# A change to a kernel

A Trainium2 kernel in raw Bass. Each change is traced through the code before it is run; then its result is given, and at the end why.

## The inputs

From the reference program:

~~~python
D_MODEL = 1024
BATCH = 1
SEQ = 256
DEPTH = 2
MEM_LEN = 256
EPS = 1e-6
D_FF = 2816
CONV_WIDTH = 3
CONV_CH = D_MODEL // 2
SWA_HEADS = 8
SWA_KV_HEADS = 2
SWA_HEAD_DIM = 64
WINDOW = 128
MOBA_HEADS = 8
MOBA_KV_HEADS = 4
MOBA_HEAD_DIM = D_MODEL // MOBA_HEADS
MOBA_BLOCK = 256
MOBA_TOPK = 3
MOBA_Q_CHUNK = 16
REL_BUCKETS = 32
REL_MAX_DIST = 128
REL_HEADS = SWA_HEADS
XA_HEADS = 4
XA_HEAD_DIM = 128
XA_W = XA_HEADS * XA_HEAD_DIM
N_EVEN = (DEPTH + 1) // 2
N_ODD = DEPTH // 2
SWA_Q_W = SWA_HEADS * SWA_HEAD_DIM
SWA_KV_W = SWA_KV_HEADS * SWA_HEAD_DIM
EVEN_IN = 3 * CONV_CH + SWA_Q_W + 2 * SWA_KV_W
EVEN_MIX = CONV_CH + SWA_Q_W
MOBA_Q_W = MOBA_HEADS * MOBA_HEAD_DIM
MOBA_KV_W = MOBA_KV_HEADS * MOBA_HEAD_DIM
ODD_IN = MOBA_Q_W + 2 * MOBA_KV_W
DEPTH_2 = 1
CHUNK = 64
D_PLE = 256
D_CONV = 512
CONV_WIDTH_2 = 31
N_HEADS_GLA = 4
D_GLA_K = 256
D_GLA_V = 512
HEAD_K = D_GLA_K // N_HEADS_GLA
HEAD_V = D_GLA_V // N_HEADS_GLA
GATE_RANK = 16
GATE_TAU = 16.0
def setup_inputs(seed=0):
    out = dict(first_inputs(seed))
    for name, value in second_inputs(seed + 1).items():
        if name != "x":
            out[name + "_2"] = value
    return out
def setup_inputs(seed=0):
    import zlib
    import numpy as np
    out = dict(_drawn_inputs(seed))
    spreads = {}
    factors = {'ffn1_norm': 3.516,
     'ev_sinks': 4.247,
     'xa_norm': 8.0,
     'mem_norm': 8.0,
     'ffn2_norm': 5.214,
     'conv_b_2': 3.878,
     'conv_ln_g_2': 3.096,
     'conv_ln_b_2': 8.0,
     'gate_b_2': 3.905,
     'gla_norm_2': 3.432,
     'ffn2_norm_2': 3.567,
     'ple_norm_2': 7.155}
    for name, (base, spread) in spreads.items():
        noise = np.random.default_rng([zlib.crc32(name.encode()), seed]).standard_normal(out[name].shape)
        drawn = base * np.exp(spread * noise) if base else spread * noise
        out[name] = __import__('jax').numpy.asarray(drawn.astype(out[name].dtype))
    for name, factor in factors.items():
        out[name] = (out[name] * factor).astype(out[name].dtype)
    return out
~~~

## The kernel

This version passes the check below. Parts that the changes do not touch are left out, as marked.

~~~python
from contextlib import ExitStack
import numpy as np
import concourse.bass as bass
from concourse import mybir
P = 128
T = 256
NT = T // P
D = 1024
KD = D // P
FF = 2816
# ... lines 11 to 20 stand in the diff
RAW = 3
SPL = 6
LEAD = SPL - 1
# ... lines 24 to 34 left out
AX = mybir.AxisListType
VECTORS, COL_OF, _at = [], {}, 0
# ... lines 37 to 42 left out
    COL_OF[_name] = _at
# ... lines 44 to 59 left out
    def next(self, name, n=1):
        self.seen[name] += n
        self.eng.wait_ge(self.sems[name], self.seen[name])
    def skip(self, name, n):
        self.seen[name] += n
def build(nc, a, out):
    units = []
    def col_unit(w, c0):
        units.append((COLS, w.rearrange("(k p) f -> p k f", p=P)[:, :, c0:c0 + UC]))
# ... lines 69 to 82 left out
    def cols_of(w, c0, n):
        for c in range(c0, c0 + n, UC):
            col_unit(w, c)
# ... lines 86 to 88 left out
    for l in range(2):
        ffn(a["ffn1_w_gate"][l], a["ffn1_w_up"][l], a["ffn1_w_down"][l])
        if l == 0:
            w = a["ev_w_in"][0]
# ... lines 93 to 100 stand in the diff
            cols_of(a["xa_w_q"][l], 0, 512)
# ... lines 102 to 110 stand in the diff
    ffn(w[:, 0:FF], w[:, FF:2 * FF], a["ffn1_w_out_2"][0])
# ... lines 112 to 127 left out
    for u, (kind, _) in enumerate(units):
        in_slot[u % RAW] += 32 if kind == PAIRED else 16
        landed.append(in_slot[u % RAW])
    with ExitStack() as ctx:
# ... lines 132 to 139 left out
        yT_hi = sb("yT_hi", [P, KD, T], F32R)
        yT_lo = sb("yT_lo", [P, KD, T], F32R)
# ... lines 142 to 146 left out
        bias = sb("bias", [P, 8, T])
# ... lines 148 to 152 left out
        scale_row = sb("scale_row", [P, T])
        small = sb("small", [P, 256])
# ... lines 155 to 157 left out
        spread = sb("spread", [8, 384])
# ... lines 159 to 164 stand in the diff
        sink, neg_sink = small[:, 8:16], small[:, 16:24]
        neg_max, top = small[:, 24:48], small[:, 48:72]
# ... lines 167 to 175 left out
        probT = arena[:, 3072:6144].rearrange("p (g c) -> p g c", c=512)
# ... lines 177 to 180 left out
        q_sb = arena[:, 6144:8192].rearrange("p (h t) -> p h t", t=T)
        k_sb = arena[:, 8192:9216].rearrange("p (h t) -> p h t", t=T)
        v_sb = arena[:, 9216:10240].rearrange("p (t d) -> p t d", t=NT)
        mem_k = arena[:, 10240:11264].rearrange("p (h t) -> p h t", t=T)
        mem_v = arena[:, 11264:12288].rearrange("p (t d) -> p t d", t=NT)
        col_rows = arena[:, 2176:2432].rearrange("p (a c) -> p a c", a=2)
        swa_k, swa_v = k_sb[:, 0, :], arena[:, 9216:9472].rearrange("p (t d) -> p t d", t=NT)
        conv_c = arena[:, 7168:8192].rearrange("p (n c) -> p n c", n=2)
        conv_u = arena[:, 8448:8960]
        conv_v = arena[:, 9472:9988].rearrange("p (n c) -> p n c", n=2)
# ... lines 191 to 223 left out
        names = """vectors_loaded first_gains_loaded first_gains_psum x_loaded x1_loaded first_half_loaded mem_loaded table_loaded sinks_loaded gain_loaded rank_loaded
            p_loaded gla_gain_loaded spread_stored spread_shifted bias_loaded out_stored
            pool_const spread_ready bias_masked gla_const rank_zero tap_diags
            vectors_psum cols_ready
# ... lines 228 to 234 stand in the diff
        sem = {n: ctx.enter_context(nc.semaphore(n)) for n in names}
        raw_ready = [ctx.enter_context(nc.semaphore(f"raw_ready{i}")) for i in range(RAW)]
        block = ctx.enter_context(nc.Block())
        def d_bank(t, n):
            return bank[:, 4 + 2 * t + n, :]
        def raw_half(v):
            kind = units[v // 2][0]
            slot = raw[:, (v // 2) % RAW, :]
            hi, lo = w_hi[:, v % SPL, :], w_lo[:, v % SPL, :]
            if kind == ROWS:
                return slot[:, (v % 2) * HALF:(v % 2 + 1) * HALF], hi, lo
            if kind == COLS:
                src = slot.rearrange("p (k f) -> p k f", k=KD)[:, :, (v % 2) * P:(v % 2 + 1) * P]
                return src, *(m.rearrange("p (k f) -> p k f", k=KD) for m in (hi, lo))
            if kind == PAIRED:
                src = slot.rearrange("p (h k i d) -> p i k h d", k=KD, h=2, i=2)[:, v % 2]
# ... lines 251 to 319 left out
        def _(pool):
# ... lines 321 to 343 left out
            pool.dma_start(bias[:, :, :], by_distance).then_inc(sem["bias_loaded"], 16)
            pool.wait_ge(sem["bias_loaded"], 16)
            pool.affine_select(out=bias[:, :, :], in_=bias[:, :, :], compare_op=ALU.is_gt, fill=MASKED, base=0,
# ... lines 347 to 353 stand in the diff
            pool.wait_ge(sem["max_ready"], 6)
            pool.dma_start(bias[:, :, :], by_distance).then_inc(sem["bias_loaded"], 16)
            pool.wait_ge(sem["half_done"], 2 * ffns[3][0])
# ... lines 357 to 371 left out
            for tile in range(DVE_TILES, 4):
                hi, lo = (memT_hi, memT_lo) if tile == 2 else (yT_hi, yT_lo)
                for m, first, n in ((hi, 0, 16), (lo, 16, CONV_TAPS - 16)):
                    m = m[:, :, :].rearrange("p k t -> p (k t)").bitcast(F32)
                    with pool.Fori(0, n) as j:
# ... lines 377 to 383 stand in the diff
                pool.tensor_tensor(m, m, scale_row[:, None, :].to_broadcast([P, 2, T]), ALU.mult)\
                    .then_inc(sem["scaled"], 1)
        N_GLA_CONST = 5 + 2 + 3
        @block.scalar
        def _(act):
            c = Counter(act, sem)
            v_next = [0]
            def split(i=None, v=None):
# ... lines 392 to 397 left out
                elif v % 2 == 0 or v == 1:
                    need = landed[v // 2]
                    act.wait_ge(raw_ready[slot], need if i is None else need + 16 * LOOP_HALVES // 2 // RAW * i)
                if v >= SPL:
                    need = v - SPL + 1
                    act.wait_ge(sem["half_done"], need if i is None else need + LOOP_HALVES * i)
# ... lines 404 to 407 left out
            def splits(n):
                for _ in range(n):
                    split()
# ... lines 411 to 430 left out
            def norm(gain, loaded=False):
                if loaded:
                    xT_his(gain, xT_hi)
                    mean_square(0)
                    mean_square(1)
                    return
                c.next("residual", 2)
                mean_square(0)
                xT_his(gain, xT_hi, ks=range(4))
                c.next("residual", 2)
                mean_square(1)
                xT_his(gain, xT_hi, ks=range(4, KD))
                split()
# ... lines 444 to 450 left out
                    act.wait_ge(sem["half_done"], plus(g_half + 2, LOOP_HALVES))
                    act.activation(gate_part[:, :, :], bank[:, 0:2, T:2 * T], ACT.Copy).then_inc(sem["gate_part_ready"], 1)
                def up_low():
                    act.wait_ge(sem["half_done"], plus(g_half + 4, LOOP_HALVES))
# ... lines 455 to 501 left out
            def evac(n, dst, b, func=ACT.Copy, src=None):
                act.wait_ge(sem["half_done"], n)
                src = bank[:, b, :] if src is None else src
                act.activation(dst, src, func).then_inc(sem["nat_sb"], 1)
            def evac_nat(n, dst, b, func=ACT.Copy):
                act.wait_ge(sem["half_done"], n)
                for t in range(NT):
                    last = act.activation(dst[:, t, :], halves(bank[:, b, :])[:, t, :], func, scale=rstd[:, t:t + 1])
# ... lines 510 to 523 stand in the diff
                        last = act.activation(sink_e[:, 4 * g:4 * g + nh], sink_in[:, 4 * g:4 * g + nh], ACT.Exp)
                    last.then_inc(sem["exp_ready"], 1)
                    yield g
            def probT_copies(groups, which):
# ... lines 528 to 534 stand in the diff
                    c.next("out_psum")
                    d, s = dst(n)
                    act.activation(d, s, ACT.Copy).then_inc(sem["y_hi_ready"], 1)
# ... lines 538 to 545 left out
            splits(LEAD - 1)
            memory_squares()
# ... lines 548 to 565 stand in the diff
            splits(2)
            next(soft)
            act.wait_ge(sem["conv_v_ready"], 1)
# ... lines 569 to 573 left out
            next(soft)
# ... lines 575 to 630 stand in the diff
# ... lines 631 to 642 left out
            act.activation(g_l, g_l, ACT.Exp).then_inc(sem["act_step"], 1)
            c.next("act_step")
            act.activation(g_l, g_l, ACT.Ln, bias=1.0).then_inc(sem["act_step"], 1)
# ... lines 646 to 658 left out
                act.wait_ge(sem["proj_sb"], PROJ_BEFORE_2 + 4 + n)
                m = sig_b[:, 2 * n:2 * n + 2, :]
                act.activation(m, m, ACT.Sigmoid).then_inc(sem["nat_sb"], 1)
# ... lines 662 to 692 left out
                act.activation(yT_hi[:, pair, :], conv_acc[:, pair, :], ACT.Copy).then_inc(sem["y_hi_ready"], 1)
# ... lines 694 to 716 left out
            act.wait_ge(sem["half_done"], n_half)
# ... lines 718 to 728 left out
        def _(dve):
            c = Counter(dve, sem)
            v_next = [0]
            def link(ins, name="dve_step"):
                ins.then_inc(sem[name], 1)
                c.next(name)
            def split(i=None, v=None):
                v = v_next[0] if v is None else v
                if v >= n_half:
                    return
                dve.wait_ge(sem["hi_ready"], v + 1 if i is None else v + 1 + LOOP_HALVES * i)
                src, hi, lo = raw_half(v)
                dve.tensor_tensor(lo, src, hi.bitcast(F32), ALU.subtract).then_inc(sem["lo_ready"], 1)
                if i is None:
                    v_next[0] += 1
            def splits(n):
                for _ in range(n):
                    split()
# ... lines 747 to 763 left out
            def xT_los(gain, hi, lo, by_bank=False, ks=range(KD)):
                for k in ks:
                    if by_bank:
                        if k % 2 == 0:
                            c.next("xT_hi_ready")
                        src = bank[:, 4 + k // 2, (k % 2) * T:(k % 2 + 1) * T]
                    else:
                        c.next("xT_hi_ready")
                        src = bank[:, k, 0:T]
                    last = dve.scalar_tensor_tensor(lo[:, k, :], src, gain_of(gain, k),
# ... lines 774 to 780 stand in the diff
                    xT_los(gain, xT_hi, xT_lo, ks=range(4))
                    dve.wait_ge(sem["half_done"], n_done)
                    residual_part(1, 1, scale)
# ... lines 784 to 791 stand in the diff
                last.then_inc(sem["diag_ready"], 1)
# ... lines 793 to 804 left out
            def scale_copy(b):
                c.next("scale_psum")
                link(dve.tensor_copy(scale_row[:, :], bank[:, b, 0:T]), "scale_ready")
            def scaled(n, dst, b):
                dve.wait_ge(sem["half_done"], n)
                dve.tensor_tensor(dst, halves(bank[:, b, :]), scale_row[:, None, :].to_broadcast([P, 2, T]), ALU.mult)\
                    .then_inc(sem["proj_sb"], 1)
# ... lines 812 to 877 left out
            def ffn(late=False):
# ... lines 879 to 892 left out
# ... lines 893 to 918 stand in the diff
                for g, (t, heads, nk) in enumerate(groups):
                    c.next("exp_ready")
# ... lines 921 to 928 left out
                    last.then_inc(sem["probs_ready"], 1)
                    yield g
            def probT_copies(groups, which):
# ... lines 932 to 938 stand in the diff
                    lo, src, hi = dst(n)
                    dve.tensor_tensor(lo, src, hi.bitcast(F32), ALU.subtract).then_inc(sem["y_lo_ready"], 1)
# ... lines 941 to 952 left out
# ... lines 953 to 962 stand in the diff
            dve.wait_ge(sem["sinks_loaded"], 16)
# ... lines 964 to 984 stand in the diff
                    ch = 2 * n + i
                    link(dve.tensor_scalar(y[:, i, :], conv_v[:, i, 0:T], cols[:, w + ch:w + ch + 1], None, ALU.mult))
                    for j in (1, 2):
# ... lines 988 to 997 stand in the diff
            next(norms)
# ... lines 999 to 1001 left out
            next(norms)
            splits(2)
# ... lines 1004 to 1012 stand in the diff
                    .then_inc(sem["conv_ready"], 1)
# ... lines 1014 to 1059 stand in the diff
            splits(2)
# ... lines 1061 to 1065 left out
            splits(2)
# ... lines 1067 to 1087 stand in the diff
            dve.wait_ge(sem["half_done"], v + 2)
            dve.tensor_tensor(rank_x[:, :], bank[:, 0, 0:T], scale_row[:, :], ALU.mult).then_inc(sem["proj_sb"], 1)
# ... lines 1090 to 1111 left out
            dve.wait_ge(sem["proj_sb"], P1 + 3)
# ... lines 1113 to 1124 left out
                dve.wait_ge(sem["nat_sb"], NAT_BEFORE_2 + 2 + 2 * n)
                dve.wait_ge(sem["scaled"], 6 + n + 1)
# ... lines 1127 to 1165 left out
            dve.wait_ge(sem["nat_sb"], NAT_BEFORE_2 + 8)
# ... lines 1167 to 1194 left out
            y_lo(2, lambda n: (yT_lo[:, pairs[n], :], conv_acc[:, pairs[n], :], yT_hi[:, pairs[n], :]))
# ... lines 1196 to 1201 stand in the diff
            dve.wait_ge(sem["gain_loaded"], 32)
            dve.wait_ge(sem["half_done"], n_half - 4)
# ... lines 1204 to 1246 left out
        def _(pe):
# ... lines 1248 to 1260 left out
            X, Y, MEM, HID = (xT_hi, xT_lo), (yT_hi, yT_lo), (memT_hi, memT_lo), (hid_hi, hid_lo)
# ... lines 1262 to 1277 left out
                    last.then_inc(sem["half_done"], 1)
            def two_units(before_last=None):
                vs = [take() for _ in range(4)]
                opening(vs, lambda n, k: products(bank[:, n // 2, (n % 2) * T:(n % 2 + 1) * T], w_cols(vs[n], k),
                                                  xk(X, k), n % 2 == 0 and k == 0, k == KD - 1, shared=True), before_last)
# ... lines 1283 to 1286 left out
                last.then_inc(sem["half_done"], 1)
# ... lines 1288 to 1301 left out
                last.then_inc(sem["half_done"], 1)
# ... lines 1303 to 1308 left out
                last.then_inc(sem["half_done"], 1)
            def take():
                v_next[0] += 1
                return v_next[0] - 1
            def col_unit(b, xs):
                for f in range(2):
                    transposed(take(), bank[:, b, f * T:(f + 1) * T], xs)
            def nat_unit(b, xs):
                v = take()
                split_ready(take(), None)
                slot = v % SPL
                for t in range(NT):
                    for k in range(KD):
                        last = products(bank[:, b, t * UC:(t + 1) * UC], tuple(m[:, k, t * P:(t + 1) * P] for m in xs),
                                        tuple(m[:, slot:slot + 2, k * P:(k + 1) * P] for m in (w_hi, w_lo)),
                                        k == 0, k == KD - 1)
                last.then_inc(sem["half_done"], 2)
            def row_half(v, out_of, ys, tile, start, stop, i=None):
                split_ready(v, i)
                for t in range(NT):
                    for n in range(2):
                        last = products(out_of(t, n), tuple(m[:, tile, t * P:(t + 1) * P] for m in ys),
                                        w_cols(v, n, 512), start, stop)
                last.then_inc(sem["half_done"], 1)
# ... lines 1333 to 1348 left out
                            last.then_inc(sem["half_done"], 1)
# ... lines 1350 to 1363 left out
            def row_units(n_tiles, ys):
                for tile in range(n_tiles - 2):
                    row_half(take(), d_bank, ys, tile, tile == 0, False)
                last_rows(take(), ys, n_tiles - 2)
                take()
            def scale_broadcast(b):
                c.next("diag_ready")
                pe.matmul(bank[:, b, 0:T], unit_sq[:, :], diag[:, :, :].rearrange("p t i -> p (t i)"), start=True,
                          stop=True).then_inc(sem["scale_psum"], 1)
            n_ffn = [0]
            def ffn(late=False, first_up=None, loaded=False):
# ... lines 1375 to 1419 left out
                if n_ffn[0] == 1:
# ... lines 1421 to 1439 stand in the diff
                        for kb in range(nk // P):
# ... lines 1441 to 1447 stand in the diff
                pe.wait_ge(sem["vectors_loaded"], 16 * (len(VECTORS) - 2))
# ... lines 1449 to 1454 left out
            def memory():
                c.next("mem_normed", 2)
                pe.wait_ge(sem["scale_ready"], 1)
# ... lines 1458 to 1469 left out
                last.then_inc(sem["out_psum"], 1)
# ... lines 1471 to 1477 left out
                x_transposes(t, range(KD))
# ... lines 1479 to 1547 stand in the diff
            q_v = (take(), take())
            def rank_half(n, first_wait):
# ... lines 1550 to 1554 left out
                last.then_inc(sem["half_done"], 1)
# ... lines 1556 to 1566 left out
            q_part(0, range(4, KD)).then_inc(sem["half_done"], 1)
            q_part(1, range(4, KD)).then_inc(sem["half_done"], 1)
# ... lines 1569 to 1637 left out
            last.then_inc(sem["out_psum"], 1)
# ... lines 1639 to 1646 left out
                    last.then_inc(sem["out_psum"], 1)
# ... lines 1648 to 1678 left out
                last.then_inc(sem["half_done"], 1)
# ... lines 1680 to 1692 left out
                            last.then_inc(sem["half_done"], 1)
# ... lines 1694 to 1709 left out
~~~

## The check

Each version is built for the chip and then run in the instruction-level simulator with its race detector on. The run must end, and the outputs must be finite and agree with the reference within bounds. A version can fail by a data race, a semaphore race, a deadlock, NaN or inf, wrong values, a read of memory that it has not written, or a refusal by the build. The simulator fills memory that was never written with NaN and refuses most reads of bytes that still belong to an earlier tile.

## Change 1, to the kernel above

~~~diff
--- before.py
+++ after.py
@@ -11,10 +11,12 @@
 UC = 256
 NJ = FF // UC
 HALF = 1024
-SWA_GROUPS = [(0, [0, 1, 2, 3], 128), (0, [4, 5, 6, 7], 128)] + [(1, [h, h + 1], 256) for h in (0, 2, 4, 6)]
+SWA_GROUPS = [g for h in (0, 4)
+              for g in ((0, [h, h + 1, h + 2, h + 3], 128), (1, [h, h + 1], 256), (1, [h + 2, h + 3], 256))]
 MOBA_GROUPS = SWA_GROUPS
-XA_GROUPS = [(t, [h, h + 1], 256) for t in range(2) for h in (0, 2)]
-PROJ_BEFORE_2 = 3 + 2 + 6 + 2
+XA_GROUPS = [(t, [h, h + 1], 256) for h in (0, 2) for t in range(2)]
+XA_BANK = 2
+PROJ_BEFORE_2 = 1 + 2
 NAT_BEFORE_2 = 7 + 4 + 2 + 4
 ACC_BEFORE_PLE = 3 * 11
 ROOT_SCALE = 0.5 * 0.375 ** 3
@@ -93,8 +95,9 @@
             pairs = w[:, 1536:2048].rearrange("(k p) (h c) -> p k h c", p=P, h=2)
             for i in range(2):
                 units.append((PAIRED, pairs[:, :, :, i * P:(i + 1) * P]))
-            col_unit(w, 2048)
-            for c in (512, 1024, 768, 1280, 0, 256):
+            for c in (512, 1024, 2048):
+                col_unit(w, c)
+            for c in (768, 1280, 0, 256):
                 col_unit(w, c)
             for r in (512, 768, 0, 256):
                 row_unit(a["ev_w_out"][0], r)
@@ -102,9 +105,10 @@
             cols_of(a["xa_w_kv"][l], 0, 1024)
         else:
             cols_of(a["od_w_in"][0], 0, 2048)
-            cols_of(a["xa_w_kv"][l], 0, 1024)
+            cols_of(a["xa_w_kv"][l], 0, 512)
             rows_of(a["od_w_out"][0])
             cols_of(a["xa_w_q"][l], 0, 512)
+            cols_of(a["xa_w_kv"][l], 512, 512)
         rows_of(a["xa_w_o"][l])
         ffn(a["ffn2_w_gate"][l], a["ffn2_w_up"][l], a["ffn2_w_down"][l])
     w = a["ffn1_w_in_2"][0]
@@ -159,6 +163,7 @@
         bank = ctx.enter_context(nc.psum_tensor("bank", [P, 8, 512], F32))
         mean_sq, rstd = small[:, 0:2], small[:, 2:4]
         both_gains = small[:, 212:220]
+        q_scale = small[:, 246:248]
         final_sq, final_rstd, final_tmp = small[:, 232:237], small[:, 238:240], small[:, 240:246]
         first_rstd = small[:, 228:230]
         mem_sq, mem_rstd = small[:, 208:210], small[:, 210:212]
@@ -228,7 +233,7 @@
             hi_ready lo_ready half_done
             residual mean_sq mem_normed diag_ready scale_psum scale_ready scaled xT_psum xT_hi_ready xT_lo_ready acc_ready
             gate_part_ready up_part_ready gate_summed up_summed gate_scaled up_scaled act_gate_ready hidden_ready hidden_hi_ready hidden_lo_ready
-            proj_sb nat_sb scores max_ready exp_ready probs_ready probT_psum probT_even probT_odd
+            q_ready proj_sb nat_sb scores max_ready exp_ready probs_ready probT_psum probT_even probT_odd
             out_psum y_hi_ready y_lo_ready conv_v_ready conv_ready conv_tap dve_step act_step
             rank_psum decays gla_operands gla_scores score_ready kv_psum states_ready ln_ready
             k_nat_psum k_nat_ready glu_ready conv_psum conv_evac o_square gated mean_psum var_in var_psum gate_ready gate_added with_gain final_sq_ready final_rstd_ready act_result dve_result""".split()
@@ -347,7 +352,7 @@
                                pattern=[[0, 8], [1, T]], channel_multiplier=-1).then_inc(sem["bias_masked"], 1)
             pool.wait_ge(sem["scale_ready"], 2)
             for n, m in enumerate((conv_c[:, 0, :], conv_u, conv_c[:, 1, :], conv_u, conv_b[:, 0, :], conv_b[:, 1, :])):
-                pool.wait_ge(sem["nat_sb"], 2 + n)
+                pool.wait_ge(sem["nat_sb"], (1, 2, 4, 5, 6, 7)[n])
                 m = m.rearrange("p (s t) -> p s t", s=2)
                 pool.tensor_tensor(m, m, scale_row[:, None, :].to_broadcast([P, 2, T]), ALU.mult)\
                     .then_inc(sem["scaled"], 1)
@@ -377,7 +382,7 @@
                         tap = cols[:, bass.ds(4 * j + (COL_OF["conv_w_2"] + 4 * first + tile), 1)]
                         pool.tensor_tensor(m[:, bass.ds(j * P, P)], ident[:, :], tap.to_broadcast([P, P]), ALU.mult)\
                             .then_inc(sem["tap_diags"], 1)
-            pool.wait_ge(sem["scale_ready"], 10)
+            pool.wait_ge(sem["scale_ready"], 8)
             for n in range(2):
                 pool.wait_ge(sem["nat_sb"], NAT_BEFORE_2 + 1 + 2 * n)
                 m = glu[:, 2 * n:2 * n + 2, PAD:PAD + T]
@@ -510,14 +515,18 @@
                 last.then_inc(sem["nat_sb"], 1)
             def halves(m):
                 return m.rearrange("p (s t) -> p s t", s=2)
-            def softmax_exp(groups, sinks, scale=1.0, from_psum=False):
+            def evac_q(n, b):
+                act.wait_ge(sem["half_done"], n)
+                act.activation(q_sb[:, 2 * b:2 * b + 2, :], halves(bank[:, b, :]), ACT.Copy).then_inc(sem["q_ready"], 1)
+            def softmax_exp(groups, sinks, from_psum=False):
                 for g, (t, heads, nk) in enumerate(groups):
                     c.next("max_ready")
                     for n in range(len(heads)):
                         m = 4 * g + n
                         dst = prob[:, g, n * nk:(n + 1) * nk]
-                        src = bank[:, g, n * nk:(n + 1) * nk] if from_psum else dst
-                        last = act.activation(dst, src, ACT.Exp, bias=neg_max[:, m:m + 1], scale=scale,
+                        src = bank[:, XA_BANK + g, n * nk:(n + 1) * nk] if from_psum else dst
+                        last = act.activation(dst, src, ACT.Exp, bias=neg_max[:, m:m + 1],
+                                              scale=q_scale[:, t:t + 1] if from_psum else 1.0,
                                               accum_out=den[:, m:m + 1])
                     if sinks:
                         nh = len(heads)
@@ -528,7 +537,7 @@
                 for g in range(len(groups)):
                     c.next("probT_psum")
                     if g % 2 == which:
-                        act.activation(probT[:, g, :], bank[:, (len(groups) + g) % 8, :], ACT.Copy)\
+                        act.activation(probT[:, g, :], bank[:, (6 + g) % 8, :], ACT.Copy)\
                             .then_inc(sem["probT_even"], 1)
             def y_hi(n_banks, dst):
                 for n in range(n_banks):
@@ -548,18 +557,21 @@
             ffn()
             norm(COL_OF["mix"])
             v = v_next[0] - LEAD
-            splits(4)
-            act.wait_ge(sem["half_done"], v + 6)
+            splits(3)
+            evac_q(v + 2, 0)
+            splits(2)
+            evac_q(v + 4, 1)
+            splits(2)
+            evac(v + 6, conv_c[:, 0, :], 6)
+            splits(2)
+            evac(v + 8, conv_u, 7)
+            splits(2)
+            act.wait_ge(sem["half_done"], v + 10)
             for t in range(NT):
                 last = act.activation(swa_v[:, t, :], bank[:, 3, t * P:(t + 1) * P], ACT.Copy,
                                       scale=rstd[:, t:t + 1])
             last.then_inc(sem["nat_sb"], 1)
-            splits(2)
             soft = softmax_exp(SWA_GROUPS, True)
-            evac(v + 8, conv_c[:, 0, :], 6)
-            splits(2)
-            evac(v + 10, conv_u, 7)
-            splits(2)
             next(soft)
             next(soft)
             evac(v + 12, conv_c[:, 1, :], 6)
@@ -575,56 +587,63 @@
             next(soft)
             evac(v + 18, conv_b[:, 1, :], 7)
             probT_copies(SWA_GROUPS, 0)
-            y_hi(2, lambda n: (yT_hi[:, 4:8, n * P:(n + 1) * P], bank[:, 4 + n, :].rearrange("p (i q) -> p i q", i=4)))
+            y_hi(4, lambda n: (yT_hi[:, 4 + 2 * (n // 2):6 + 2 * (n // 2), (n % 2) * P:(n % 2 + 1) * P],
+                               bank[:, 4 + 2 * (n % 2) + n // 2, 0:T].rearrange("p (i q) -> p i q", i=2)))
             splits(2)
             for n in range(2):
                 act.wait_ge(sem["conv_ready"], n + 1)
                 act.activation(yT_hi[:, 2 * n:2 * n + 2, :], halves(conv_y[:, n, :]), ACT.Copy).then_inc(sem["y_hi_ready"], 1)
-            splits(7)
-            def cross(l, kv):
+            splits(6)
+            def cross(l):
                 norm(COL_OF["xa"] + KD * l)
                 v = v_next[0] - LEAD
+                splits(3)
+                evac_q(v + 2, 0)
+                splits(2)
+                evac_q(v + 4, 1)
+                if l == 0:
+                    for n in range(2):
+                        evac(v + 6 + 2 * n, mem_k[:, 2 * n:2 * n + 2, :], 4 + n, src=halves(bank[:, 4 + n, :]))
+                        splits(2)
+                    v += 4
+                for _ in softmax_exp(XA_GROUPS, False, from_psum=True):
+                    pass
+                for n in range(2):
+                    evac(v + 6 + 2 * n, mem_v[:, :, n * T:(n + 1) * T], 6 + n, src=halves(bank[:, 6 + n, :]))
+                    if n == 0:
+                        splits(2)
+                probT_copies(XA_GROUPS, 0)
+                y_hi(2, lambda n: (yT_hi[:, 2 * n:2 * n + 2, :], halves(bank[:, XA_BANK + n, :])))
                 splits(4)
-                soft = softmax_exp(XA_GROUPS, False, 128.0 ** -0.5, from_psum=True)
-                if kv:
-                    mem_kv(4, lambda n: [next(soft) for _ in range(4 if n == 1 else 0)], (0, 1, 2))
-                else:
-                    for _ in soft:
-                        pass
-                probT_copies(XA_GROUPS, 0)
-                y_hi(2, lambda n: (yT_hi[:, 0:4, n * P:(n + 1) * P], bank[:, n, :].rearrange("p (i q) -> p i q", i=4)))
-                splits(5 if kv else 3)
-            def mem_kv(b0, between, split_after):
-                v = v_next[0] - LEAD
-                for n in range(4):
-                    b = b0 + n % 2 if b0 == 6 else b0 + n
-                    if n < 2:
-                        evac(v + 2 + 2 * n, mem_k[:, 2 * n:2 * n + 2, :], b, src=halves(bank[:, b, :]))
-                    else:
-                        evac(v + 2 + 2 * n, mem_v[:, :, (n - 2) * T:(n - 1) * T], b, src=halves(bank[:, b, :]))
-                    if n in split_after:
-                        splits(2)
-                    between(n)
-            cross(0, True)
+            cross(0)
             norm(COL_OF["ffn2"])
             ffn()
             norm(COL_OF["ffn1"] + KD)
             ffn()
             norm(COL_OF["mix"] + KD)
             v = v_next[0] - LEAD
-            splits(12)
+            splits(1)
+            for n in range(4):
+                splits(2)
+                evac_q(v + 2 + 2 * n, n)
+            splits(4)
+            soft = softmax_exp(MOBA_GROUPS, False)
             for n in range(2):
+                next(soft)
                 evac_nat(v + 14 + 2 * n, v_sb[:, :, n * T:(n + 1) * T], 6 + n)
                 splits(2)
-            soft = softmax_exp(MOBA_GROUPS, False)
-            mem_kv(6, lambda n: next(soft), (0, 1, 2))
+            next(soft)
+            evac(v + 18, mem_k[:, 0:2, :], 6, src=halves(bank[:, 6, :]))
+            splits(2)
+            next(soft)
+            evac(v + 20, mem_k[:, 2:4, :], 7, src=halves(bank[:, 7, :]))
             for _ in soft:
                 pass
             probT_copies(MOBA_GROUPS, 0)
-            y_hi(4, lambda n: (yT_hi[:, 4 * (n % 2):4 * (n % 2) + 4, (n // 2) * P:(n // 2 + 1) * P],
-                               bank[:, 4 + n, :].rearrange("p (i q) -> p i q", i=4)))
-            splits(9)
-            cross(1, False)
+            y_hi(4, lambda n: (yT_hi[:, 4 * (n // 2):4 * (n // 2) + 4, (n % 2) * P:(n % 2 + 1) * P],
+                               bank[:, 4 + 2 * (n % 2) + n // 2, :].rearrange("p (i q) -> p i q", i=4)))
+            splits(8)
+            cross(1)
             norm(COL_OF["ffn2"] + KD)
             ffn()
             def second_squares():
@@ -774,7 +793,7 @@
                                                     hi[:, k, :].bitcast(F32), ALU.mult, ALU.subtract)
                     if not by_bank or k % 2:
                         last.then_inc(sem["xT_lo_ready"], 1)
-            def norm(gain, loaded=False, scale=None, n_done=None):
+            def norm(gain, loaded=False, scale=None, n_done=None, q_factor=None):
                 if loaded:
                     xT_los(gain, xT_hi, xT_lo)
                 else:
@@ -784,8 +803,8 @@
                     xT_los(gain, xT_hi, xT_lo, ks=range(4, KD))
                     split()
                 rstd_of_both()
-                if gain != "both":
-                    diagonal()
+                if q_factor is not None:
+                    link(dve.tensor_scalar(q_scale, rstd, q_factor, None, ALU.mult))
             def diagonal():
                 for t in range(NT):
                     last = dve.tensor_scalar(diag[:, t, :], ident[:, :], rstd[:, t:t + 1], None, ALU.mult)
@@ -893,26 +912,29 @@
                 return f.v0 + FFN_HALVES
             def halves(m):
                 return m.rearrange("p (s t) -> p s t", s=2)
-            def logits(groups, sinks, scale, biased):
+            def logits(groups, sinks, biased):
                 for g, (t, heads, nk) in enumerate(groups):
                     c.next("scores")
                     nh = len(heads)
                     m = slice(4 * g, 4 * g + nh)
                     if biased:
                         dst = prob[:, g, :].rearrange("p (h k) -> p h k", k=nk)
-                        link(dve.scalar_tensor_tensor(dst, bank[:, g, :].rearrange("p (h k) -> p h k", k=nk), scale,
+                        link(dve.scalar_tensor_tensor(dst, bank[:, g, :].rearrange("p (h k) -> p h k", k=nk),
+                                                      q_scale[:, t:t + 1],
                                                       bias[:, heads[0]:heads[0] + nh, T - nk:T], ALU.mult, ALU.add))
                         link(dve.tensor_reduce(top[:, m], dst, AX.X, ALU.max))
                     else:
-                        link(dve.tensor_reduce(top[:, m], bank[:, g, :].rearrange("p (h k) -> p h k", k=nk), AX.X,
-                                               ALU.max))
+                        link(dve.tensor_reduce(top[:, m], bank[:, XA_BANK + g, :].rearrange("p (h k) -> p h k", k=nk),
+                                               AX.X, ALU.max))
                     if sinks:
                         link(dve.scalar_tensor_tensor(neg_max[:, m], top[:, m], -1.0,
                                                       neg_sink[:, heads[0]:heads[0] + nh], ALU.mult, ALU.min))
                         dve.tensor_tensor(sink_in[:, m], sink[:, heads[0]:heads[0] + nh], neg_max[:, m], ALU.add)\
                             .then_inc(sem["max_ready"], 1)
+                    elif biased:
+                        dve.tensor_scalar(neg_max[:, m], top[:, m], -1.0, None, ALU.mult).then_inc(sem["max_ready"], 1)
                     else:
-                        dve.tensor_scalar(neg_max[:, m], top[:, m], -1.0 if biased else -scale, None, ALU.mult)\
+                        dve.tensor_scalar(neg_max[:, m], top[:, m], q_scale[:, t:t + 1], -1.0, ALU.mult, ALU.mult)\
                             .then_inc(sem["max_ready"], 1)
                     yield g
             def normalise(groups, sinks):
@@ -932,7 +954,7 @@
                 for g in range(len(groups)):
                     c.next("probT_psum")
                     if g % 2 == which:
-                        dve.tensor_copy(probT[:, g, :], bank[:, (len(groups) + g) % 8, :]).then_inc(sem["probT_odd"], 1)
+                        dve.tensor_copy(probT[:, g, :], bank[:, (6 + g) % 8, :]).then_inc(sem["probT_odd"], 1)
             def y_lo(n_banks, dst):
                 for n in range(n_banks):
                     c.next("y_hi_ready")
@@ -953,10 +975,12 @@
             link(dve.tensor_copy(cols[:, 0:FIRST_COLS], bank[:, 7, T:T + FIRST_COLS]), "cols_ready")
             split()
             norm(COL_OF["ffn1"], loaded=True)
+            diagonal()
             splits(LEAD - 1)
             memory_scale()
             end = ffn()
-            norm(COL_OF["mix"], scale=0.5, n_done=end)
+            norm(COL_OF["mix"], scale=0.5, n_done=end, q_factor=0.125)
+            diagonal()
             v = v_next[0] - LEAD
             for n in range(2):
                 link(dve.memset(conv_v[:, n, 0:2], 0.0))
@@ -964,21 +988,12 @@
             link(dve.tensor_scalar(neg_sink, sink, -1.0, None, ALU.mult))
             split()
             scale_copy(5)
-            scaled(v + 2, q_sb[:, 0:2, :], 0)
-            split()
-            scaled(v + 4, q_sb[:, 2:4, :], 1)
-            splits(2)
-            dve.wait_ge(sem["half_done"], v + 6)
-            dve.tensor_tensor(swa_k, bank[:, 2, 0:T], scale_row[:, :], ALU.mult).then_inc(sem["proj_sb"], 1)
-            splits(2)
-            dve.wait_ge(sem["bias_masked"], 1)
-            soft = logits(SWA_GROUPS, True, 0.125, True)
-            norms = normalise(SWA_GROUPS, True)
-            def conv(n):
+            splits(8)
+            def conv_product(n):
                 dve.wait_ge(sem["scaled"], 2 * n + 2)
-                dve.tensor_tensor(conv_v[:, :, 2:2 + T], halves(conv_c[:, n, :]), halves(conv_u), ALU.mult)\
-                    .then_inc(sem["conv_v_ready"], 1)
-                c.next("conv_v_ready")
+                link(dve.tensor_tensor(conv_v[:, :, 2:2 + T], halves(conv_c[:, n, :]), halves(conv_u), ALU.mult),
+                     "conv_v_ready")
+            def conv_taps(n):
                 y = halves(conv_y[:, n, :])
                 w = COL_OF["conv_w"]
                 for i in range(2):
@@ -988,10 +1003,16 @@
                         wj = w + 4 * j + ch
                         link(dve.scalar_tensor_tensor(y[:, i, :], conv_v[:, i, j:j + T], cols[:, wj:wj + 1],
                                                       y[:, i, :], ALU.mult, ALU.add))
-            splits(4)
-            next(soft)
-            next(soft)
-            conv(0)
+            conv_product(0)
+            dve.wait_ge(sem["half_done"], v + 9)
+            dve.tensor_tensor(swa_k, bank[:, 2, 0:T], scale_row[:, :], ALU.mult).then_inc(sem["proj_sb"], 1)
+            splits(2)
+            conv_taps(0)
+            dve.wait_ge(sem["bias_masked"], 1)
+            soft = logits(SWA_GROUPS, True, True)
+            norms = normalise(SWA_GROUPS, True)
+            next(soft)
+            next(soft)
             next(soft)
             splits(2)
             next(soft)
@@ -1004,9 +1025,11 @@
             for _ in norms:
                 pass
             probT_copies(SWA_GROUPS, 1)
-            y_lo(2, lambda n: (yT_lo[:, 4:8, n * P:(n + 1) * P], bank[:, 4 + n, :].rearrange("p (i q) -> p i q", i=4),
-                               yT_hi[:, 4:8, n * P:(n + 1) * P]))
-            conv(1)
+            y_lo(4, lambda n: (yT_lo[:, 4 + 2 * (n // 2):6 + 2 * (n // 2), (n % 2) * P:(n % 2 + 1) * P],
+                               bank[:, 4 + 2 * (n % 2) + n // 2, 0:T].rearrange("p (i q) -> p i q", i=2),
+                               yT_hi[:, 4 + 2 * (n // 2):6 + 2 * (n // 2), (n % 2) * P:(n % 2 + 1) * P]))
+            conv_product(1)
+            conv_taps(1)
             for n in range(2):
                 dve.wait_ge(sem["scaled"], 5 + n)
                 dve.tensor_tensor(conv_y[:, n, :], conv_y[:, n, :], conv_b[:, n, :], ALU.mult)\
@@ -1014,46 +1037,43 @@
             split()
             y_lo(2, lambda n: (yT_lo[:, 2 * n:2 * n + 2, :], halves(conv_y[:, n, :]), yT_hi[:, 2 * n:2 * n + 2, :]))
             v = v_next[0] - LEAD
-            splits(8)
+            splits(7)
             add_residual(1.0)
-            end = v + 9
-            def cross(l, kv, end):
-                norm(COL_OF["xa"] + KD * l, scale=1.0, n_done=end)
-                v = v_next[0] - LEAD
-                scale_copy(7)
-                for n in range(2):
-                    scaled(v + 2 + 2 * n, q_sb[:, 2 * n:2 * n + 2, :], n)
-                    splits(2)
-                if kv:
-                    splits(4)
-                for _ in logits(XA_GROUPS, False, 128.0 ** -0.5, False):
+            end = v + 8
+            def cross(l, end):
+                norm(COL_OF["xa"] + KD * l, scale=1.0, n_done=end, q_factor=128.0 ** -0.5)
+                splits(6 if l == 0 else 2)
+                for _ in logits(XA_GROUPS, False, False):
                     pass
+                splits(2)
                 for _ in normalise(XA_GROUPS, False):
                     pass
-                if kv:
-                    splits(2)
+                splits(3)
                 probT_copies(XA_GROUPS, 1)
-                y_lo(2, lambda n: (yT_lo[:, 0:4, n * P:(n + 1) * P], bank[:, n, :].rearrange("p (i q) -> p i q", i=4),
-                                   yT_hi[:, 0:4, n * P:(n + 1) * P]))
+                y_lo(2, lambda n: (yT_lo[:, 2 * n:2 * n + 2, :], halves(bank[:, XA_BANK + n, :]),
+                                   yT_hi[:, 2 * n:2 * n + 2, :]))
                 v = v_next[0] - LEAD
-                rest = 6 if kv else 4
-                splits(rest - 1)
+                splits(4)
                 add_residual(1.0)
-                return v + rest
-            end = cross(0, True, end)
+                return v + 5
+            end = cross(0, end)
             norm(COL_OF["ffn2"], scale=1.0, n_done=end)
+            diagonal()
             end = ffn()
             norm(COL_OF["ffn1"] + KD, scale=0.5, n_done=end)
+            diagonal()
             end = ffn()
-            norm(COL_OF["mix"] + KD, scale=0.5, n_done=end)
+            norm(COL_OF["mix"] + KD, scale=0.5, n_done=end, q_factor=128.0 ** -0.5)
+            diagonal()
             v = v_next[0] - LEAD
+            splits(3)
             scale_copy(7)
-            for n in range(6):
-                scaled(v + 2 + 2 * n, q_sb[:, 2 * n:2 * n + 2, :] if n < 4 else k_sb[:, 2 * n - 8:2 * n - 6, :], n)
-                splits(2)
-            splits(4)
+            splits(5)
+            for n in range(2):
+                scaled(v + 10 + 2 * n, k_sb[:, 2 * n:2 * n + 2, :], 4 + n)
+                splits(2 if n == 0 else 1)
             dve.wait_ge(sem["bias_loaded"], 32)
-            soft = logits(MOBA_GROUPS, False, 128.0 ** -0.5, True)
+            soft = logits(MOBA_GROUPS, False, True)
             norms = normalise(MOBA_GROUPS, False)
             next(soft)
             next(soft)
@@ -1067,21 +1087,24 @@
             next(soft)
             next(norms)
             next(soft)
+            splits(2)
             for _ in norms:
                 pass
             probT_copies(MOBA_GROUPS, 1)
-            y_lo(4, lambda n: (yT_lo[:, 4 * (n % 2):4 * (n % 2) + 4, (n // 2) * P:(n // 2 + 1) * P],
-                               bank[:, 4 + n, :].rearrange("p (i q) -> p i q", i=4),
-                               yT_hi[:, 4 * (n % 2):4 * (n % 2) + 4, (n // 2) * P:(n // 2 + 1) * P]))
+            y_lo(4, lambda n: (yT_lo[:, 4 * (n // 2):4 * (n // 2) + 4, (n % 2) * P:(n % 2 + 1) * P],
+                               bank[:, 4 + 2 * (n % 2) + n // 2, :].rearrange("p (i q) -> p i q", i=4),
+                               yT_hi[:, 4 * (n // 2):4 * (n // 2) + 4, (n % 2) * P:(n % 2 + 1) * P]))
             v = v_next[0] - LEAD
-            splits(9)
+            splits(8)
             add_residual(1.0)
-            end = cross(1, False, v + 10)
+            end = cross(1, v + 9)
             norm(COL_OF["ffn2"] + KD, scale=1.0, n_done=end)
+            diagonal()
             end = ffn()
             norm("both", scale=0.5, n_done=end)
             end = ffn(late=True)
             norm(COL_OF["mix_2"], scale=0.5, n_done=end)
+            diagonal()
             v = v_next[0] - LEAD
             split()
             scale_copy(7)
@@ -1196,6 +1219,7 @@
             splits(4)
             add_residual(1.0)
             norm(COL_OF["ffn2_2"], scale=1.0, n_done=v + 8)
+            diagonal()
             end = ffn()
             norm(COL_OF["ple_2"], scale=0.5, n_done=end)
             splits(10)
@@ -1421,19 +1445,20 @@
                     vectors()
                 down(NJ - 1, v0 + FFN_HALVES - 2)
                 v_next[0] = v0 + FFN_HALVES
-            def score_groups(groups, q_of, k_of):
-                for g, (t, heads, nk) in enumerate(groups):
+            def score_groups(groups, q_of, k_of, which=None, b0=0):
+                for g in range(len(groups)) if which is None else which:
+                    t, heads, nk = groups[g]
                     for n, h in enumerate(heads):
-                        last = pe.matmul(bank[:, g, n * nk:(n + 1) * nk], q_of(h, t), k_of(h, nk), start=True, stop=True)
+                        last = pe.matmul(bank[:, b0 + g, n * nk:(n + 1) * nk], q_of(h, t), k_of(h, nk), start=True, stop=True)
                     last.then_inc(sem["scores"], 1)
             def transpose_probs(groups):
                 for g, (t, heads, nk) in enumerate(groups):
                     c.next("probs_ready")
                     for blk in range(4):
-                        last = pe.transpose(bank[:, (len(groups) + g) % 8, blk * P:(blk + 1) * P],
+                        last = pe.transpose(bank[:, (6 + g) % 8, blk * P:(blk + 1) * P],
                                             prob[:, g, blk * P:(blk + 1) * P], ident[:, :])
                     last.then_inc(sem["probT_psum"], 1)
-            def values(groups, v_of, out_of, last_head):
+            def values(groups, v_of, out_of, last_of):
                 for g, (t, heads, nk) in enumerate(groups):
                     c.next("probT_odd" if g % 2 else "probT_even")
                     for n, h in enumerate(heads):
@@ -1441,7 +1466,7 @@
                             blk = n * (nk // P) + kb
                             last = pe.matmul(out_of(h, t), v_of(h, kb), probT[:, g, blk * P:(blk + 1) * P],
                                              start=kb == 0, stop=kb == nk // P - 1)
-                        if h in last_head:
+                        if (t, h) in last_of:
                             last.then_inc(sem["out_psum"], 1)
             def vectors():
                 pe.wait_ge(sem["up_summed"], NJ)
@@ -1479,69 +1504,90 @@
             ffn(loaded=True)
             two_units()
             scale_broadcast(5)
+            col_unit(6, X)
+            col_unit(7, X)
             transposed(take(), bank[:, 2, 0:T], X)
             natural(take(), bank[:, 3, 0:T].rearrange("p (t f) -> p t f", t=NT), X)
-            col_unit(6, X)
-            col_unit(7, X)
-            c.next("proj_sb", 3)
-            c.next("nat_sb", 1)
+            c.next("q_ready", 2)
+            c.next("proj_sb")
+            c.next("nat_sb", 3)
             score_groups(SWA_GROUPS,
                          lambda h, t: q_sb[64 * (h // 4):64 * (h // 4) + 64, h % 4, t * P:(t + 1) * P],
                          lambda h, nk: swa_k[64 * (h // 4):64 * (h // 4) + 64, 0:nk])
-            for b in (6, 7, 6, 7):
+            col_unit(6, X)
+            col_unit(7, X)
+            for b in (6, 7):
                 c.next("nat_sb")
                 col_unit(b, X)
             c.next("nat_sb", 2)
+            head_ends = ((0, 3), (1, 3), (0, 7), (1, 7))
             transpose_probs(SWA_GROUPS)
             values(SWA_GROUPS, lambda h, kb: swa_v[:, kb, 64 * (h // 4):64 * (h // 4) + 64],
-                   lambda h, t: bank[64 * (h % 2):64 * (h % 2) + 64, 4 + t, (h // 2) * P:(h // 2 + 1) * P], (7,))
-            c.next("y_lo_ready", 2)
-            for tile in (4, 5, 6, 7):
+                   lambda h, t: bank[64 * (h % 2):64 * (h % 2) + 64, 4 + 2 * t + h // 4,
+                                     (h % 4 // 2) * P:(h % 4 // 2 + 1) * P], head_ends)
+            for tile in (4, 6):
+                c.next("y_lo_ready", 2)
                 row_half(take(), d_bank, Y, tile, tile == 4, False)
+                row_half(take(), d_bank, Y, tile + 1, False, False)
             c.next("y_lo_ready", 2)
             for tile in (0, 1):
                 row_half(take(), d_bank, Y, tile, False, False)
             last_rows(take(), Y, 2)
             take()
-            def cross(kv):
-                two_units(lambda: scale_broadcast(7))
-                if kv:
+            def cross(l):
+                two_units()
+                if l == 0:
                     for b in (4, 5):
                         col_unit(b, MEM)
                     c.next("nat_sb", 2)
-                c.next("proj_sb", 2)
-                score_groups(XA_GROUPS, lambda h, t: q_sb[:, h, t * P:(t + 1) * P], lambda h, nk: mem_k[:, h, :])
-                if kv:
-                    for b in (6, 7):
-                        nat_unit(b, MEM)
-                    c.next("nat_sb", 2)
+                for which in ((0, 1), (2, 3)):
+                    c.next("q_ready")
+                    score_groups(XA_GROUPS, lambda h, t: q_sb[:, h, t * P:(t + 1) * P], lambda h, nk: mem_k[:, h, :],
+                                 which, XA_BANK)
+                for b in (6, 7):
+                    nat_unit(b, MEM)
+                c.next("nat_sb", 2)
                 transpose_probs(XA_GROUPS)
                 values(XA_GROUPS, lambda h, kb: mem_v[:, kb, h * P:(h + 1) * P],
-                       lambda h, t: bank[:, t, h * P:(h + 1) * P], (3,))
-                c.next("y_lo_ready", 2)
-                row_units(4, Y)
-            cross(True)
+                       lambda h, t: bank[:, XA_BANK + h // 2, (h % 2) * T + t * P:(h % 2) * T + (t + 1) * P],
+                       ((1, 1), (1, 3)))
+                c.next("y_lo_ready")
+                for tile in (0, 1):
+                    row_half(take(), d_bank, Y, tile, tile == 0, False)
+                c.next("y_lo_ready")
+                last_rows(take(), Y, 2)
+                take()
+            cross(0)
             ffn()
             ffn()
-            two_units(lambda: scale_broadcast(7))
-            for b in range(2, 6):
+            two_units()
+            col_unit(2, X)
+            scale_broadcast(7)
+            for b in (3, 4, 5):
                 col_unit(b, X)
+            for which in ((0, 1, 2), (3, 4, 5)):
+                c.next("q_ready", 3 if which[0] == 0 else 1)
+                c.next("proj_sb")
+                score_groups(MOBA_GROUPS, lambda h, t: q_sb[:, h, t * P:(t + 1) * P],
+                             lambda h, nk: k_sb[:, h // 2, 0:nk], which)
             for b in (6, 7):
                 nat_unit(b, X)
-            c.next("proj_sb", 6)
-            c.next("nat_sb", 2)
-            score_groups(MOBA_GROUPS, lambda h, t: q_sb[:, h, t * P:(t + 1) * P], lambda h, nk: k_sb[:, h // 2, 0:nk])
-            for n, b in enumerate((6, 7, 6, 7)):
-                if n >= 2:
-                    c.next("nat_sb")
-                (col_unit if n < 2 else nat_unit)(b, MEM)
+            for b in (6, 7):
+                c.next("nat_sb")
+                col_unit(b, MEM)
             c.next("nat_sb", 2)
             transpose_probs(MOBA_GROUPS)
             values(MOBA_GROUPS, lambda h, kb: v_sb[:, kb, (h // 2) * P:(h // 2 + 1) * P],
-                   lambda h, t: bank[:, 4 + 2 * t + h // 4, (h % 4) * P:(h % 4 + 1) * P], (3, 7))
-            c.next("y_lo_ready", 4)
-            row_units(8, Y)
-            cross(False)
+                   lambda h, t: bank[:, 4 + 2 * t + h // 4, (h % 4) * P:(h % 4 + 1) * P], head_ends)
+            c.next("y_lo_ready", 2)
+            for tile in range(4):
+                row_half(take(), d_bank, Y, tile, tile == 0, False)
+            c.next("y_lo_ready", 2)
+            for tile in (4, 5):
+                row_half(take(), d_bank, Y, tile, False, False)
+            last_rows(take(), Y, 6)
+            take()
+            cross(1)
             ffn()
             ffn(late=True)
             rank_v = (take(), take())
~~~

### Trace

1. The diff, in order:
- Constants: SWA/MOBA groups become (t0: 4 heads), (t1: 2), (t1: 2) per half of the heads; XA groups are head-major; XA_BANK=2; PROJ_BEFORE_2=3.
- Units: conv columns move ahead of swa k/v; the l=1 memory V columns follow xa_w_q.
- `q_scale = small[:, 246:248]`; new semaphore q_ready; Pool nat_sb targets (1,2,4,5,6,7); scale_ready target 10→8.
- ACT: evac_q copies raw q; exp reads bank 2+g with scale q_scale; probT copies read bank (6+g)%8; y_hi order and banks change; split counts change.
- DVE: explicit diagonal() calls; logits with q_scale; conv split into product and taps; y_lo order and banks change; swa_k waits v+9.
- PE: score_groups takes `which` and `b0`; out_psum is raised by (t, h) pairs; output projections start after part of y_lo_ready.

2. Does q_scale overlap a neighbour? final_tmp ends at 246 and small is 256 wide. q_scale is written by a linked DVE op in norm. ACT reads it after max_ready, which comes later on DVE. A [P,1] slice is legal as the DVE scalar and the ACT scale.

3. Semaphore totals. proj_sb now counts swa_k (1) and k_sb (2) = 3, equal to PROJ_BEFORE_2. nat_sb: 7 in SWA, 4 in cross 0, 2+2 in MOBA, 2 in cross 1 = 17, equal to 7+4+2+4. The two crosses no longer scale_copy, so 10→8 fits. q_ready: ACT raises 2, 2, 4, 2; PE takes 2, 1+1, 3+1, 1+1.

4. Pool order in SWA. ACT raises nat_sb for conv_c0 (1), conv_u (2), swa_v (3), then conv_c1 (4) and the rest. Pool's (1,2,4,5,6,7) skips swa_v, and `conv_product(0)` waits scaled 2, so both operands are scaled by then.

5. Split budget. Cross 0 has 4+8+4 = 16 halves; DVE: 1+6+2+3+4 = 16; ACT: 1+3+2+2+2+2+4 = 16. Cross 1 has 12; DVE: 1+2+2+3+4 = 12; ACT: 1+3+2+2+4 = 12. MOBA has 8+4+4+4+8 = 28; ACT: 1+1+8+4+4+2+8 = 28. In SWA each of ACT and DVE gains one split early and loses one at the end (7→6, 8→7). The `end` values v+8, v+9 and v+5 agree.

6. Can the SWA opening deadlock? DVE finishes lo through v+13 before conv_product(0). Hi of v+13 needs half_done v+8 and follows evac_q(v+4) and evac(v+6), all fed by halves already split. swa_k waits v+9, which is half v+8. PE's scores then need q_ready 2, proj_sb 1, nat_sb 3, and none of these waits on the scores. It progresses.

7. Is a diagonal missing? crosses drop both diagonal and broadcast. ple_2 also loses its diagonal; whether PE broadcasts there lies in left-out lines, so no finding.

8. Score banks. SWA scores write banks 0..5: q in 0,1 is gated by q_ready, bank 2 by proj_sb, bank 3 by nat_sb, and bank 5's scale broadcast is read before swa_k. MOBA groups 0-2 need q_ready 3 (bank 2 freed) and k 0,1; groups 3-5 need the fourth q and second k. Banks and operands are both covered.

9. Values in SWA. Transposes use banks 6,7,0,1,2,3. Outputs go to `4 + 2 * t + h // 4`: g0→bank 4, g1,g2→6, g3→5, g4,g5→7. Bank 6 is first written by g1, after the waits for g0's and g1's probT copies; bank 7 by g4, after g1's copy. out_psum rises at (0,3), (1,3), (0,7), (1,7), so in order for banks 4, 6, 5, 7. y_hi reads `4 + 2 * (n % 2) + n // 2` = 4, 6, 5, 7. Order and tiles agree: n=0,1 give tiles 4,5 and n=2,3 give tiles 6,7.

10. Who frees banks 5 and 7 before the output projection? PE runs:
`for tile in (4, 6): c.next("y_lo_ready", 2)` then `row_half(take(), d_bank, Y, tile, tile == 4, False)`.
The first trip waits only for y_lo n=0 and n=1, which read banks 4 and 6. Then row_half loops t in 0..1 and n in 0..1 over `bank[:, 4 + 2 * t + n, :]`, so banks 4, 5, 6, 7, with start=True and 512 columns. Bank 5 columns 0:256 still hold heads 4-7 of t=0, and bank 7 those of t=1.

11. Could another wait cover it? The readers are `act.activation(d, s, ACT.Copy)` for n=2 (bank 5) and n=3 (bank 7), then DVE's subtract on the same banks. DVE raises the second y_lo_ready before it issues its n=2 read, so that value cannot cover the n=2,3 reads.
row_half's other wait is split_ready for half base+18 (4+2+12 halves precede it). After y_lo(4), DVE has split() and splits(7) left out of 26 in all; the final v_next is base+5+25+1-1 = base+30, so v_next at y_lo is base+22. Correcting the form of that sum: the norm's own split brings v_next to base+5, and 25 remain, 8 of them after y_lo, giving base+5+17 = base+22. Half base+18 was split earlier on DVE, and likewise on ACT, so lo_ready and hi_ready add no order. The replaced code waited for both y copies of banks 4 and 5 before any row_half.

12. So PE's write to bank 5 and the ACT and DVE reads of bank 5 are unordered; the same holds for bank 7. The Trainium skill's page on PSUM says a TensorE write and a ScalarE or VectorE access in one bank and quadrant at once is a collision, and that guarding should be by bank. Here even the bytes overlap, since columns 0:256 are both read and written.

13. MOBA repeats it: outputs in 4,6,5,7, a wait of 2 out of 4, then tile 0 with start=True into all of 4..7. It is met later.

14. Cross is different: outputs sit in banks 2 and 3 (`XA_BANK + h // 2`), and row_half writes 4..7. After `c.next("y_lo_ready")` once, tiles 0,1 touch no bank still to be read; bank 3 is read apart. Score banks 4,5 were consumed before probs_ready, and 6,7 before probT_even and probT_odd. No fault.

15. Weighing: counts, splits, operands and the new q path agree as far as printed. One fault is present on every schedule as a missing order: after the first pair of SWA y tiles, PE overwrites banks 5 and 7 while ACT and DVE have yet to read them. A race detector should meet it in the first attention block, before any output is compared and before the MOBA copy of the same fault. Stale or overwritten values would be a consequence of it. The forecast is a data race on PSUM.

Verdict before the run: it fails with a data race (chance of passing: 4 in 100).

### Result

The version failed with a data race.

~~~text
PsumBankConflict: PSUM bank conflict (core 0): PE WRITE(bank) and the earlier Activation READ(bank) both use PSUM bank 5, partitions 0-31, and nothing orders them: the earlier instruction is Activation instruction #203 and engine PE is only synchronized with Activation instructions through #202.
Prior Instruction I-1174 : ACT Activation wait:S[out_psum]>=3 out=[dt.float32r@yT_hi_set+1536:[[2048, 128], [256, 2], [1, 128]]] in=[dt.float32@bank_set+2560:[[4096, 128], [1, 256]], 0, 1, 0] func=ActivationFunctionType.Copy  update:S[y_hi_ready]++1
Current Instruction I-6674 :  PE Matmult out=[dt.float32@bank_set+2560:[[4096, 128], [1, 512]]] in=[dt.float32r@w_hi_set+512:[[6144, 128], [1, 512]], dt.float32r@yT_hi_set+1024:[[2048, 128], [1, 128]]] start_tensor_calc=True stop_tensor_calc=False tile_size=(128, 128) tile_position=(0, 0) 
~~~

## Trying a fix

Step 10 found it: the PE write of 512 columns at `bank_set+2560` is `row_half`'s tile 4 into bank 5; the Activation read waiting `S[out_psum]>=3` is `y_hi` n=2. Both attention blocks must await four `y_lo_ready`, because step 13's MOBA copy has the same early start.

~~~diff
--- before.py
+++ after.py
@@ -1526,6 +1526,6 @@
                    lambda h, t: bank[64 * (h % 2):64 * (h % 2) + 64, 4 + 2 * t + h // 4,
                                      (h % 4 // 2) * P:(h % 4 // 2 + 1) * P], head_ends)
+            c.next("y_lo_ready", 4)
             for tile in (4, 6):
-                c.next("y_lo_ready", 2)
                 row_half(take(), d_bank, Y, tile, tile == 4, False)
                 row_half(take(), d_bank, Y, tile + 1, False, False)
@@ -1580,8 +1580,7 @@
             values(MOBA_GROUPS, lambda h, kb: v_sb[:, kb, (h // 2) * P:(h // 2 + 1) * P],
                    lambda h, t: bank[:, 4 + 2 * t + h // 4, (h % 4) * P:(h % 4 + 1) * P], head_ends)
-            c.next("y_lo_ready", 2)
+            c.next("y_lo_ready", 4)
             for tile in range(4):
                 row_half(take(), d_bank, Y, tile, tile == 0, False)
-            c.next("y_lo_ready", 2)
             for tile in (4, 5):
                 row_half(take(), d_bank, Y, tile, False, False)
~~~

Each fourth `y_lo_ready` follows the ACT and DVE reads of banks 4 to 7, so every first projection write is ordered. The totals awaited stay the same. All four `out_psum` counts precede the wait and the y copies need no further split, so no deadlock appears. The remaining risk is a second fault hidden in later blocks or left-out lines, such as the dropped `ple_2` diagonal; passing is likely. Chance of passing: 82 in 100.

The patched version passed the check.

The run confirms that waiting for all four `y_lo_ready` closes the conflict and causes no deadlock in the simulator; the patched version was not run on a chip. The patch cures the fault. It gives up the overlap of the first projection tiles with the later y copies in both attention blocks. The MOBA hunk was not tested alone, so its need rests on the code. The printed lines show no further place.

## Why change 1 failed

The deciding rule is that two engines must be ordered per PSUM bank and quadrant. It comes from the message and from the Trainium skill's PSUM page.

Before the change, the SWA outputs used only banks 4 and 5, and PE waited for both y copies before any `row_half`. MOBA waited for all four copies before `row_units(8, Y)`.

A chip would be exposed too: by that page an overlap raises PSUM_COLLISION and spoils reads, and here the unread bytes themselves are overwritten. That was not run.

The trace in hindsight. No fault was found in the steps that decided it, 10 and 11: a wait for 2 of 4 `y_lo_ready`, against a `row_half` that writes banks 4 to 7. A recount of step 11's splits agrees.

The MOBA repeat in step 13 was not reached by the failing run; the patched version waits for four there as well. Its pass in the simulator agrees with the counts of steps 3 and 5, the progress claim of step 6 and the cross banks of step 14. Step 7's doubt about `ple_2` rested on left-out lines; the patched version keeps that edit, and the simulator found no fault in it.

To carry over. When one wait for a whole set of PSUM reads is split so that a consumer starts after part of them, list every bank that the consumer writes before it waits for the rest, and check that each one's readers are covered by the part already waited for or by another order.
